# A change to a kernel

A Trainium2 kernel in raw Bass. Each change is traced through the code before it is run; then its result is given, and at the end why.

## The inputs

From the reference program:

~~~python
D_MODEL = 1024
BATCH = 1
SEQ = 512
DEPTH = 1
HEAD_DIM = 64
SWA_Q_HEADS = 8
SWA_KV_HEADS = 2
SWA_WINDOW = 128
FOX_HEADS = 8
BLOCK = 128
ROPE_THETA = 10000.0
N_EXPERTS = 32
TOP_K = 4
D_FF_EXPERT = D_MODEL
SWIGLU_LIMIT = 7.0
SWIGLU_ALPHA = 1.702
EPS = 1e-6
NEG = -1e30
ATTN_SCALE = HEAD_DIM ** -0.5
SWA_Q_W = SWA_Q_HEADS * HEAD_DIM
SWA_KV_W = SWA_KV_HEADS * HEAD_DIM
FOX_W = FOX_HEADS * HEAD_DIM
IN_SPLITS = (SWA_Q_W, SWA_KV_W, SWA_KV_W, FOX_W, FOX_W, FOX_W, FOX_HEADS, 2 * D_MODEL)
IN_W = SWA_Q_W + 2 * SWA_KV_W + 3 * FOX_W + FOX_HEADS + 2 * D_MODEL
kernel_name = "hybrid_swa_sink_fox_moe_block"
_drawn_inputs = setup_inputs
def setup_inputs(seed: int = 0) -> dict:
    key = jax.random.key(seed)
    ks = jax.random.split(key, 24)
    f32 = jnp.float32
    def nrm(k, shape, scale):
        return jax.random.normal(k, shape, f32) * scale
    L = DEPTH
    return {
        "x": nrm(ks[0], (BATCH, SEQ, D_MODEL), 1.0),
        "positions": (jnp.arange(SEQ, dtype=jnp.int32)[None, :]
                      + jax.random.randint(ks[1], (BATCH, 1), 0, 4096, dtype=jnp.int32)),
        "norm1_g": 1.0 + nrm(ks[2], (L, D_MODEL), 0.02),
        "w_in": nrm(ks[3], (L, D_MODEL, IN_W), D_MODEL ** -0.5),
        "b_forget": 3.0 + nrm(ks[4], (L, FOX_HEADS), 0.5),
        "b_gate": nrm(ks[5], (L, 2 * D_MODEL), 0.02),
        "q_norm_swa": 1.0 + nrm(ks[6], (L, HEAD_DIM), 0.02),
        "k_norm_swa": 1.0 + nrm(ks[7], (L, HEAD_DIM), 0.02),
        "sinks": nrm(ks[8], (L, SWA_Q_HEADS), 0.5),
        "q_norm_fox": 1.0 + nrm(ks[9], (L, HEAD_DIM), 0.02),
        "k_norm_fox": 1.0 + nrm(ks[10], (L, HEAD_DIM), 0.02),
        "w_o_swa": nrm(ks[11], (L, SWA_Q_W, D_MODEL), SWA_Q_W ** -0.5),
        "w_o_fox": nrm(ks[12], (L, FOX_W, D_MODEL), FOX_W ** -0.5),
        "w_out": nrm(ks[13], (L, D_MODEL, D_MODEL), D_MODEL ** -0.5),
        "norm2_g": 1.0 + nrm(ks[14], (L, D_MODEL), 0.02),
        "w_router": nrm(ks[15], (L, D_MODEL, N_EXPERTS), D_MODEL ** -0.5),
        "b_router": nrm(ks[16], (L, N_EXPERTS), 0.01),
        "w_gate_up": nrm(ks[17], (L, N_EXPERTS, D_MODEL, 2 * D_FF_EXPERT), D_MODEL ** -0.5),
        "b_gate_up": nrm(ks[18], (L, N_EXPERTS, 2 * D_FF_EXPERT), 0.01),
        "w_down": nrm(ks[19], (L, N_EXPERTS, D_FF_EXPERT, D_MODEL), D_FF_EXPERT ** -0.5),
        "b_down": nrm(ks[20], (L, N_EXPERTS, D_MODEL), 0.01),
    }
def setup_inputs(seed=0):
    import zlib
    import numpy as np
    out = dict(_drawn_inputs(seed))
    spreads = {}
    factors = {'b_gate': 4.408,
     'q_norm_swa': 3.457,
     'k_norm_swa': 3.969,
     'sinks': 31.057,
     'k_norm_fox': 3.563,
     'b_gate_up': 8.0,
     'b_down': 8.0}
    for name, (base, spread) in spreads.items():
        noise = np.random.default_rng([zlib.crc32(name.encode()), seed]).standard_normal(out[name].shape)
        drawn = base * np.exp(spread * noise) if base else spread * noise
        out[name] = __import__('jax').numpy.asarray(drawn.astype(out[name].dtype))
    for name, factor in factors.items():
        out[name] = (out[name] * factor).astype(out[name].dtype)
    return out
~~~

## The kernel

This version passes the check below. Parts that the changes do not touch are left out, as marked.

~~~python
from contextlib import ExitStack
import numpy as np
import concourse.bass as bass
from concourse import mybir
F32 = mybir.dt.float32
F32R = mybir.dt.float32r
BF16 = mybir.dt.bfloat16
I32 = mybir.dt.int32
ALU = mybir.AluOpType
ACT = mybir.ActivationFunctionType
AX = mybir.AxisListType
P = 128
HD = 64
ROPE_THETA = 10000.0
TOP_K = 4
LIMIT = 7.0
ALPHA = 1.702
EPS = 1e-6
NEG = -1e30
SCALE = HD ** -0.5
GW = 256
GROUP = 32
N_GROUPS = 3
SLOTS = GROUP * N_GROUPS
MAGIC = 12582912.0
TWO_PI = 2.0 * np.pi
# ... lines 27 to 29 left out
def bc(ap, axis, n):
    new = ap.unsqueeze(axis)
    shape = list(new.shape)
    shape[axis] = n
    return new.broadcast_to(shape)
def hybrid_block(nc, x, positions, norm1_g, w_in, b_forget, b_gate, q_norm_swa, k_norm_swa, sinks,
                 q_norm_fox, k_norm_fox, w_o_swa, w_o_fox, w_out, norm2_g, w_router, b_router,
                 w_gate_up, b_gate_up, w_down, b_down, out):
    T, D = x.shape[1:]
    NB, KD = T // P, D // P
    HF = b_forget.shape[1]
    HQ = sinks.shape[1]
    QW, FW = HQ * HD, HF * HD
    KV = (w_in.shape[2] - QW - 3 * FW - HF - 2 * D) // (2 * HD)
    KVW = KV * HD
    QKV = QW + 2 * KVW + 3 * FW
    E, F = w_gate_up.shape[1], w_down.shape[2]
    F2 = 2 * F
    assert (NB, KD, HQ, HF, KV, E, F, QKV) == (4, 8, 8, 8, 2, 32, 1024, 2304)
    KA, VA, QF = QW, QW + KVW, QW + 2 * KVW
    KF, VF = QF + FW, QF + 2 * FW
    FL, GATE = QKV, QKV + HF
    SWA_H, FOX_H = HQ + KV, 2 * HF
    N_QKV, N_GATE, N_O, N_OUT = QKV // GW, 2 * D // GW, D // GW, D // GW
    N_WIDE = N_QKV // 2
    QKV_OUT = N_WIDE + N_QKV % 2
    KH = KD // 2
    G_GATE, G_O = N_QKV, N_QKV + N_GATE
    G_OUT = G_O + N_O
    G_END = G_OUT + N_OUT
    SMALL, N_SMALL = 2 * GROUP, E // 2
    MAX_EXTRA = T * TOP_K // SMALL - 1
    LEVELS = -(-T // SMALL) - 1
    ITEMS = 2 * E + 2
    PAIRS = E // 2 - 1
    MAX_PAIRS = PAIRS + -(-MAX_EXTRA // 2)
# ... lines 66 to 70 left out
    with ExitStack() as ctx:
# ... lines 72 to 75 left out
            def __init__(self, size):
                self.start, self.end = Region.top, Region.top + size
                self.at = self.start
                Region.top = self.end
                assert self.end <= nc.sbuf_usable_end, (self.end, nc.sbuf_usable_end)
            def rewind(self, offset=0):
                self.at = self.start + offset
            def put(self, name, shape, dt=F32):
                size = int(np.prod(shape[1:])) * (2 if dt == BF16 else 4)
                t = nc.alloc_sbuf_tensor_at(name, shape, dt, offset=self.at)
                Region.offset[name] = self.at
                self.at += (size + 31) // 32 * 32
                assert self.at <= self.end, (name, self.at - self.end)
                return t
        def in_place_of(old, name, shape, dt=F32):
            return nc.alloc_sbuf_tensor_at(name, shape, dt, offset=Region.offset[old])
        K = 1024
# ... lines 93 to 121 left out
        x_tok = xreg.put("x_tok", [P, NB, D])
# ... lines 123 to 140 left out
        xg = r2.put("xg", [SLOTS, D])
        xT = r2.put("xT", [P, KD, SLOTS])
# ... lines 143 to 164 left out
        HN = SWA_H + FOX_H
        ident = const.put("ident", [P, P])
# ... lines 167 to 190 left out
        g2_near = const.put("g2_near", [P, KD])
# ... lines 192 to 226 left out
        put_even, put_even_b = in_place_of("upto", "put_even", [P, T], F32R), in_place_of("c_rows", "put_even_b", [P, T], F32R)
        put_odd = in_place_of("w_rt", "put_odd", [P, T], F32R)
# ... lines 229 to 275 left out
        gu_tok = r1.put("gu_tok", [P, N_GROUPS, F // 2])
        act_g = r1.put("act_g", [P, KD, SLOTS])
        act_u = r1.put("act_u", [P, KD, SLOTS])
        act_s = r1.put("act_s", [P, KD, SLOTS])
        gate_all = r1.put("gate_all", [P, ITEMS, 2])
        ps = ctx.enter_context(nc.psum_tensor("ps", [P, 8, 512], F32))
        xT_a = ps[:, 6, 0:5 * SLOTS].rearrange("p (k s) -> p k s", k=5)
        xT_b = ps[:, 7, 0:3 * SLOTS].rearrange("p (k s) -> p k s", k=3)
        list_v = ps[:, 3, 0:10].rearrange("p (a n) -> p a n", a=2)
        cnt_col, order_row, big_ps = ps[0:E, 4, 64:65], ps[0:1, 0, 0:E], ps[:, 0, E:2 * E]
        extra_ps = ps[:, 3, 128:128 + 3 * E].rearrange("p (a x) -> p a x", a=3)
        h2_dram = nc.dram_tensor("h2_dram", (T, D), F32, kind="Internal").ap()
        x_v = x[0].rearrange("(c p) d -> p c d", p=P)
        w_in_v = w_in[0].rearrange("(k p) n -> p k n", p=P)
        w_oa_v = w_o_swa[0].rearrange("(k p) n -> p k n", p=P)
# ... lines 291 to 294 left out
        def sem(name):
            return ctx.enter_context(nc.semaphore(name))
# ... lines 297 to 323 left out
        h2_ready, h2_stored = sem("h2_ready"), sem("h2_stored")
# ... lines 325 to 334 left out
        row_sum, gates_step = sem("row_sum"), sem("gates_step")
        sel_ready, list_ps, idx_ready, xg_in = sem("sel_ready"), sem("list_ps"), sem("idx_ready"), sem("xg_in")
        xT_ps, xT_ready = sem("xT_ps"), sem("xT_ready")
        gu_used = [sem(f"gu_used{q}") for q in range(KD // 2)]
        bank_done, rows_kept, gu_turned, gu_out = sem("bank_done"), sem("rows_kept"), sem("gu_turned"), sem("gu_out")
        g_ready, u_ready, sig_ready, gs_ready = sem("g_ready"), sem("u_ready"), sem("sig_ready"), sem("gs_ready")
        a_ready = sem("a_ready")
        dn_used = [sem(f"dn_used{j}") for j in (0, 1)]
        y_high, y_kept, put_ready = sem("y_high"), sem("y_kept"), sem("put_ready")
        sums_ps, sums_added, out_done = sem("sums_ps"), sem("sums_added"), sem("out_done")
        row_copied, turn = sem("row_copied"), sem("turn")
        x_raw, token_ready = sem("x_raw"), sem("token_ready")
        def groups(i):
            return N_GROUPS - i % 2
        def groups_before(i):
            return 3 * i - i // 2
        def lists_before(i):
            return 2 * i - i // 2
        def counted(per_pair, at, pair):
            return at if pair is None else pair * per_pair + at
        def gu_chunk(k):
            return gu_head[:, k, :] if k < 6 else gu_tail[:, k - 6, :]
        def dn_chunk(i, j):
            return (dn_odd0, dn_odd1)[j][:, :] if i % 2 else dn_even[:, j, :]
        def every_second(t):
            return slice(t // 2 * 2 * P + t % 2, (t // 2 + 1) * 2 * P, 2)
        def every_fourth(t):
            return slice(t // 4 * 4 * P + t % 4, (t // 4 + 1) * 4 * P, 4)
        units = [(c, b, h) for c in reversed(range(NB)) for b in (0, 1) for h in range(8)]
        NU = len(units)
        NP = NU // 2
        QKT = [(s, j) for s in range(4) for j in range((HQ // 2, KV, HF // 2, HF // 2)[s])]
        QKT_BANK = (4, 5, 2, 3)
        def turned(s, j):
            bank = ps[:, QKT_BANK[QKT.index((s, j)) % 4], :]
            return (qaT, kaT, qfT, kfT)[s][:, j, :], bank, (1.0, 1.0, g_fx[:, 0:1], g_fx[:, 1:2])[s]
        def width(n):
            c, fox, _ = units[n]
            return (c + 1) * P if fox else min(c + 1, 2) * P
        block = ctx.enter_context(nc.Block())
        @block.sync
        def _(sp):
            for c in range(NB):
                sp.dma_start(x_tok[:, c, :], x_v[:, c, :]).then_inc(x_in[c], 16)
            for g in range(G_END):
                if g >= 2:
# ... lines 381 to 385 left out
                elif g < G_O:
                    c0 = g * GW if g < G_GATE else GATE + (g - G_GATE) * GW
                    sp.dma_start(dst, w_in_v[:, :, c0:c0 + GW]).then_inc(s, 16)
                elif g < G_OUT:
                    c0 = (g - G_O) * GW
                    sp.dma_start(dst[:, 0:4], w_oa_v[:, :, c0:c0 + GW]).then_inc(s, 16)
                    sp.dma_start(dst[:, 4:8], w_ob_v[:, :, c0:c0 + GW]).then_inc(s, 16)
                else:
                    c0 = (g - G_OUT) * GW
                    sp.dma_start(dst, w_out_v[:, :, c0:c0 + GW]).then_inc(s, 16)
                if g == 0:
                    sp.dma_start(wfl[:, :, 0:HF], w_in_v[:, :, FL:FL + HF]).then_inc(wfl_in, 16)
# ... lines 398 to 412 left out
            def load_gu(e, q):
                src = w_gu_v[e, q] if isinstance(e, int) else w_gu_v[bass.ds(e, 1), q].rearrange("a p n -> (a p) n")
                two = gu_head[:, 2 * q:2 * q + 2, :] if q < 3 else gu_tail[:, :, :]
                sp.dma_start(two.rearrange("p a n -> p (a n)"), src).then_inc(gu_in[q], 16)
            def load_dn(e, i, j):
                src = w_dn_v[e, j] if isinstance(e, int) else w_dn_v[bass.ds(e, 1), j].rearrange("a p n -> (a p) n")
                sp.dma_start(dn_chunk(i, j), src).then_inc(dn_in[i % 2][j], 16)
# ... lines 420 to 434 left out
            e1 = sp.value_load(experts[0:1, 1:2], min_val=0, max_val=E - 1)
            sp.wait_ge(xg_in, 16)
            for j in (0, 1):
                load_dn(e1, 1, j)
            def gu_free(q, i, pair=None):
                if q < KD // 2 - 1:
                    sp.wait_ge(gu_used[q], counted(2, i, pair))
                else:
                    sp.wait_ge(bank_done, counted(5, groups_before(i), pair))
# ... lines 444 to 464 left out
            def then(ins):
                steps[0] += 1
                ins.then_inc(pool_step, 1)
                pool.wait_ge(pool_step, steps[0])
# ... lines 469 to 527 left out
            def gather(i):
                n = 2 * GROUP if i % 2 else SLOTS
                g.indirect_dma_start(out=xg[0:n, :], out_offset=None, in_=h2_dram[:, :],
                                     in_offset=bass.IndirectOffsetOnAxis(ap=idx_g[0:n, 0:1], axis=0)).then_inc(xg_in, 16)
            def put(table, n):
                g.tensor_scalar(table[:, :], token_of[:, :], put_row[:, n:n + 1], None, ALU.is_equal).then_inc(put_ready, 1)
# ... lines 534 to 584 left out
            def split_high(g):
                act.wait_ge(stage_in[g % 2], stage_waits[g])
                if g >= 2:
                    act.wait_ge(group_done, g - 1)
                sc.copy(st_h[:, g % 2], st_w[:, g % 2]).then_inc(split_hi, 1)
# ... lines 590 to 646 left out
            def keep_even_turned(m):
                act.wait_ge(pT_ps, m + 1)
                if m >= 2:
                    act.wait_ge(pv_done, m - 1)
                sc.copy(pT_sb[:, 0, 0:width(m)], ps[:, 4, 0:width(m)]).then_inc(pT_even, 1)
# ... lines 652 to 674 left out
            def keep_odd(k):
                act.wait_ge(h2T_ps, k + 1)
                sc.activation(h2T[:, k, :], ps[:, 5, :], ACT.Identity,
                              scale=vcol[:, 8 + k:9 + k]).then_inc(h2T_out[1], 1)
# ... lines 679 to 697 left out
            def keep_rows(i, pair=None):
                if i > 0:
                    act.wait_ge(gu_turned, counted(5, groups_before(i), pair))
                for n in range(groups(i)):
                    act.wait_ge(bank_done, counted(5, groups_before(i) + n + 1, pair))
                    sc.copy(gu_tok[:, n, :], ps[:, n, :]).then_inc(rows_kept, 1)
            def sigmoid(i, pair=None):
                s = slice(0, groups(i) * GROUP)
                act.wait_ge(g_ready, counted(2, i + 1, pair))
                if i > 0:
                    act.wait_ge(gs_ready, counted(2, i, pair))
                sc.activation(act_s[:, :, s], act_g[:, :, s], ACT.Sigmoid, scale=ALPHA).then_inc(sig_ready, 1)
            def weigh(i, pair=None):
                col = slice(i, i + 1) if pair is None else bass.ds(pair * 2 + i, 1)
                act.wait_ge(dn_used[1], counted(2, i + 1, pair))
                for a in (0,) if i % 2 else (0, 1):
                    ins = sc.activation(y_hi[i % 2 * 2 + a][:, :], ps[:, 4 + a, :], ACT.Identity,
                                        scale=gate_all[:, col, a:a + 1].rearrange("p a n -> p (a n)"))
                ins.then_inc(y_high, 1)
# ... lines 717 to 731 left out
        def _(dve):
            v = nc.vector
            steps = [0]
            def then(ins):
                steps[0] += 1
                ins.then_inc(dve_step, 1)
                dve.wait_ge(dve_step, steps[0])
            def split_low(g):
                dve.wait_ge(split_hi, g + 1)
                v.tensor_tensor(st_l[:, g % 2], st_w[:, g % 2], st_h[:, g % 2].bitcast(F32),
                                ALU.subtract).then_inc(split_lo, 1)
# ... lines 743 to 859 left out
            def finish_block(u):
                c, b, _ = units[8 * u]
                dve.wait_ge(probs, 8 * u + 8)
                sums = den[:, 8 * u:8 * u + 8]
                if b == 0:
                    dve.wait_ge(snk_exp, u // 2 + 1)
                    then(v.tensor_tensor(sums, sums, snk[:, :], ALU.add))
                then(v.reciprocal(rden[:, 8 * u:8 * u + 8], sums))
                dve.wait_ge(pv_done, 8 * u + 8)
                v.tensor_tensor(o_tok[:, c, b * QW:(b + 1) * QW].rearrange("p (h d) -> p h d", d=HD),
                                ps[:, 6 + b, :].rearrange("p (h d) -> p h d", d=HD),
                                bc(rden[:, 8 * u:8 * u + 8], 2, HD), ALU.mult).then_inc(o_out, 1)
# ... lines 872 to 899 left out
            def merge_low(j):
                dve.wait_ge(m_hi, j + 1)
                v.tensor_tensor(mT_l[:, j, :], merge_s[:, j % 2, :], mT_h[:, j, :].bitcast(F32),
                                ALU.subtract).then_inc(m_ready, 1)
# ... lines 904 to 923 left out
            def keep_even(k):
                dve.wait_ge(h2T_ps, k + 1)
                v.tensor_scalar(h2T[:, k, :], ps[:, 4, :], vcol[:, 8 + k:9 + k], None, ALU.mult).then_inc(h2T_out[0], 1)
# ... lines 927 to 954 left out
            least = bc(top8[:, :, TOP_K - 1], 2, E)
            v.tensor_tensor(r_ex[:, :, :], lg[:, :, :], bc(top8[:, :, 0], 2, E), ALU.subtract).then_inc(r_shifted, 1)
            v.tensor_tensor(r_eq[:, :, :], lg[:, :, :], least, ALU.is_equal)
            then(v.tensor_tensor(r_gt[:, :, :], lg[:, :, :], least, ALU.is_gt))
# ... lines 959 to 977 left out
            def item(i, pair):
                return slice(i, i + 1) if pair is None else bass.ds(pair * 2 + i, 1)
            def choose(i, e, pair=None):
                n = 1 if i % 2 else 2
                for c in range(NB):
                    ins = v.tensor_scalar(sel[:, c, 0:n], slot_of[:, 0:n, :], first_place[:, item(i, pair)],
                                          slot_tab[:, c, e], ALU.add, ALU.is_equal)
                ins.then_inc(sel_ready, 1)
            def pick(i, e, pair=None):
                dve.wait_ge(list_ps, counted(2, i, pair))
                v.tensor_copy(row_now[:, :, :], row_tab[:, :, bass.ds(e, 1), :].rearrange("p c a t -> p c (a t)"))
                choose(i, bass.ds(e, 1), pair)
            def keep_gates(i, pair=None):
                n = 1 if i % 2 else 2
                own_gates = gate_all[:, item(i, pair), 0:n].rearrange("p a n -> p (a n)")
                then_gates(v.tensor_reduce(own_gates, list_v[:, 0:n, 2:5], AX.X, ALU.add), i, 1, pair)
                then_gates(v.scalar_tensor_tensor(out=own_gates, in0=place_of[:, 0:n], scalar=low_place[:, item(i, pair)],
                                                  in1=own_gates, op0=ALU.is_ge, op1=ALU.mult), i, 2, pair)
                v.scalar_tensor_tensor(out=own_gates, in0=place_of[:, 0:n], scalar=end_place[:, item(i, pair)],
                                       in1=own_gates, op0=ALU.is_lt, op1=ALU.mult)
            def then_gates(ins, i, step, pair):
                ins.then_inc(gates_step, 1)
                dve.wait_ge(gates_step, counted(4, 2 * i + step, pair))
            def index(i, pair=None):
                n = 1 if i % 2 else 2
                dve.wait_ge(list_ps, counted(2, i + 1, pair))
                if i > 0:
                    dve.wait_ge(xg_in, counted(32, 16 * i, pair))
                v.tensor_reduce(row_f[:, 0:n], list_v[:, 0:n, 0:2], AX.X, ALU.add).then_inc(row_sum, 1)
                dve.wait_ge(row_sum, counted(2, i + 1, pair))
                v.tensor_copy(idx_g[0:2 * GROUP, :], row_f[0:2 * GROUP, 0:1])
                if i % 2 == 0:
                    v.tensor_copy(idx_g[2 * GROUP:SLOTS, :], row_f[2 * GROUP:SLOTS, 1:2])
                v.tensor_copy(row_all[:, item(i, pair), 0:n].rearrange("p a n -> p (a n)"), row_f[:, 0:n]).then_inc(idx_ready, 1)
            def move_first_rows():
                dve.wait_ge(x_raw, 1)
                v.tensor_tensor(xT[:, 0:5, :], xT_a, bc(g2_near[:, 0:5], 2, SLOTS), ALU.mult)
                v.tensor_tensor(xT[:, 5:KD, :], xT_b, bc(g2_near[:, 5:KD], 2, SLOTS), ALU.mult).then_inc(xT_ready, 1)
            def turn_rows(i, pair=None):
                rows = slice(0, groups(i) * GROUP)
                dve.wait_ge(xg_in, counted(32, 16 * i + 16, pair))
                dve.wait_ge(bank_done, counted(5, groups_before(i), pair))
                near = xg[:, :].rearrange("s (k p a) -> s p k a", p=P, a=2)
                for n in range(groups(i)):
                    s = slice(n * GROUP, (n + 1) * GROUP)
                    for q in range(4):
                        r = slice(q * GROUP, (q + 1) * GROUP)
                        ins = v.transpose(xT[r, :, s].rearrange("r (k a) s -> r k a s", a=2),
                                          near[s, r].rearrange("s p k a -> s k a p"))
                ins.then_inc(x_raw, 1)
                dve.wait_ge(x_raw, counted(2, i + 1, pair))
                v.tensor_tensor(xT[:, :, rows], xT[:, :, rows], bc(g2_near[:, :], 2, groups(i) * GROUP), ALU.mult).then_inc(xT_ready, 1)
            def activate(i, e, pair=None):
                at = bgu[:, e, :] if isinstance(e, int) else bgu[:, bass.ds(e, 1), :].rearrange("p a j -> p (a j)")
                rows = slice(0, groups(i) * GROUP)
                if i > 0:
                    dve.wait_ge(a_ready, counted(2, i, pair))
                for n in range(groups(i)):
                    s = slice(n * GROUP, (n + 1) * GROUP)
                    halves = ps[:, n, :].rearrange("p (a k s) -> p a k s", a=2, s=GROUP)
                    dve.wait_ge(gu_turned, counted(5, groups_before(i) + n + 1, pair))
                    v.tensor_tensor(act_g[:, :, s], halves[:, 0], bc(at[:, 0:KD], 2, GROUP), ALU.add)
                    ins = v.tensor_tensor(act_u[:, :, s], halves[:, 1], bc(at[:, KD:2 * KD], 2, GROUP), ALU.add)
                ins.then_inc(gu_out, 1)
                dve.wait_ge(gu_out, counted(2, i + 1, pair))
                v.tensor_scalar(act_g[:, :, rows], act_g[:, :, rows], LIMIT, None, ALU.min).then_inc(g_ready, 1)
                v.tensor_scalar(act_u[:, :, rows], act_u[:, :, rows], LIMIT, -LIMIT, ALU.min, ALU.max).then_inc(u_ready, 1)
                dve.wait_ge(sig_ready, counted(2, i + 1, pair))
                v.tensor_tensor(act_g[:, :, rows], act_g[:, :, rows], act_s[:, :, rows], ALU.mult).then_inc(gs_ready, 1)
                dve.wait_ge(gs_ready, counted(2, i + 1, pair))
                dve.wait_ge(u_ready, counted(2, i + 1, pair))
                if i > 0:
                    dve.wait_ge(dn_used[1], counted(2, i, pair))
                v.scalar_tensor_tensor(out=aT[:, :, rows], in0=act_u[:, :, rows], scalar=1.0, in1=act_g[:, :, rows],
                                       op0=ALU.add, op1=ALU.mult).then_inc(a_ready, 1)
            def keep_low(i, pair=None):
                col = slice(i, i + 1) if pair is None else bass.ds(pair * 2 + i, 1)
                dve.wait_ge(y_high, counted(2, i + 1, pair))
                for a in (0,) if i % 2 else (0, 1):
                    n = i % 2 * 2 + a
                    ins = v.scalar_tensor_tensor(out=y_lo[n][:, :], in0=ps[:, 4 + a, :],
                                                 scalar=gate_all[:, col, a:a + 1].rearrange("p a n -> p (a n)"),
                                                 in1=y_hi[n][:, :].bitcast(F32), op0=ALU.mult, op1=ALU.subtract)
                ins.then_inc(y_kept, 1)
            def add_sums(c, n):
                dve.wait_ge(sums_ps, n)
                v.tensor_tensor(x_tok[:, c, :], x_tok[:, c, :], ps[:, 6:8, :].rearrange("p h n -> p (h n)"),
                                ALU.add).then_inc(sums_added, 1)
            def add_bias(c):
                for m in (2 * c, 2 * c + 1):
                    n0 = m % 2 * 512
                    dve.wait_ge(bdn_ps, m + 1)
                    v.tensor_tensor(x_tok[:, c, n0:n0 + 512], x_tok[:, c, n0:n0 + 512], ps[:, 4 + m % 2, :],
                                    ALU.add).then_inc(bdn_out, 1)
            dve.wait_ge(slots_ready, 1)
            choose(0, slice(0, 1))
            then(v.reciprocal(zsum[:, :], zsum[:, :]))
            v.tensor_tensor(r_gt[:, :, :], r_ex[:, :, :], bc(zsum[:, :], 2, E), ALU.mult).then_inc(gates_ready, 1)
            index(0)
            dve.wait_ge(cnt_ps, 1)
# ... lines 1078 to 1095 left out
            dve.wait_ge(h2_stored, 16 * NB)
            keep_gates(0)
            add_bias(0)
            dve.wait_ge(order_ready, 1)
            e = dve.value_load(experts[0:1, 1:2], min_val=0, max_val=E - 1)
            pick(1, e)
            move_first_rows()
            then(v.scalar_tensor_tensor(out=cnt[:, :], in0=big_row[:, :], scalar=-1.0 * GROUP, in1=cnt[:, :],
                                        op0=ALU.mult, op1=ALU.add))
            then(v.tensor_tensor(over[:, :, :], bc(cnt[:, :], 2, LEVELS), bc(levels[:, :], 1, E), ALU.is_gt))
            then(v.tensor_reduce(ext[:, :], over[:, :, :], AX.X, ALU.add))
            then(v.tensor_tensor_scan(ext_in[:, :], ext[:, :], zeros[:, :], 0.0, ALU.add, ALU.add))
            then(v.tensor_tensor(ext_ex[:, :], ext_in[:, :], ext[:, :], ALU.subtract))
# ... lines 1109 to 1141 left out
            add_bias(3)
            dve.wait_ge(bdn_out, 8)
            dve.sem_inc(y_kept, 1)
            dve.sem_inc(sums_added, 1)
            index(2)
            keep_gates(2)
            turn_rows(1)
            activate(0, 0)
            n_pairs = dve.value_load(pairs[0:1, 0:1], min_val=PAIRS, max_val=MAX_PAIRS)
            with dve.Fori(0, n_pairs) as pair:
                for i in (1, 2):
                    e = dve.value_load(experts[0:1, bass.ds(pair * 2 + i, 1)], min_val=0, max_val=E - 1)
                    later = dve.value_load(experts[0:1, bass.ds(pair * 2 + (i + 2), 1)], min_val=0, max_val=E - 1)
                    pick(i + 2, later, pair)
                    if i == 2:
                        for c in range(NB):
                            add_sums(c, pair * 4 + (c + 1))
                    index(i + 2, pair)
                    keep_gates(i + 2, pair)
                    turn_rows(i + 1, pair)
                    activate(i, e, pair)
                    keep_low(i - 1, pair)
            keep_low(0, n_pairs)
            for c in range(NB):
                add_sums(c, n_pairs * 4 + (c + 1))
            e = dve.value_load(experts[0:1, bass.ds(n_pairs * 2 + 1, 1)], min_val=0, max_val=E - 1)
            activate(1, e, n_pairs)
            keep_low(1, n_pairs)
            for c in range(NB):
                dve.wait_ge(sums_added, n_pairs * 4 + (c + 2))
                add_sums(c, n_pairs * 4 + (c + 5))
        @block.tensor
        def _(pe):
            pe.wait_ge(ident_done, 1)
            pe.wait_ge(rows_in, 64)
            pe.transpose(ps[:, 6, 0:32], vec_rows[:, :], ident[0:32, 0:32]).then_inc(rows_ps, 1)
            for j in range(2 * KD):
                ins = pe.transpose(ps[:, 7, j * E:(j + 1) * E], bgu_rows[:, every_fourth(j)], ident[0:E, 0:E])
            ins.then_inc(rows_ps, 1)
            for k in range(KD):
# ... lines 1182 to 1187 left out
                ins.then_inc(hT_ps, 1)
            def rows_times_group(dst, xh, xl, wh, wl, waits):
                n = xh.shape[1]
                for k in range(n):
                    if waits:
                        pe.wait_ge(m_ready, k + 1)
                    pe.matmul(dst, xh[:, k], wh[:, k], start=(k == 0), stop=False)
                    pe.matmul(dst, xh[:, k], wl[:, k], start=False, stop=False)
                    ins = pe.matmul(dst, xl[:, k], wh[:, k], start=False, stop=(k == n - 1))
                return ins
            def group_times_rows(dst, wh, wl, xh, xl):
                n = wh.shape[1]
                for k in range(n):
                    pe.matmul(dst, wh[:, k], xh[:, k], start=(k == 0), stop=False)
                    pe.matmul(dst, wh[:, k], xl[:, k], start=False, stop=False)
                    ins = pe.matmul(dst, wl[:, k], xh[:, k], start=False, stop=(k == n - 1))
                return ins
            def token_group(bank, buffer, xh, xl, waits=False):
                for c in range(NB):
                    dst = ps[:, bank + c // 2, c % 2 * GW:(c % 2 + 1) * GW]
                    s = slice(c * P, (c + 1) * P)
                    ins = rows_times_group(dst, xh[:, :, s], xl[:, :, s], st_h[:, buffer], st_l[:, buffer],
                                           waits and c == 0)
                ins.then_inc(group_done, 1)
            def wide_half(w, half):
                k0 = half * KH
                for c in range(NB):
# ... lines 1215 to 1225 left out
            for w in range(N_WIDE):
                if w >= 2:
                    pe.wait_ge(group_out, w - 1)
                for half in (0, 1):
                    pe.wait_ge(split_lo, 2 * w + half + 1)
                    wide_half(w, half)
            pe.wait_ge(wfl_ready, 1)
# ... lines 1233 to 1245 left out
            def gate_group(b):
                for d in (0, 1):
                    s = slice(d * P, (d + 1) * P)
                    ins = group_times_rows(ps[:, 2 * b + d, :], st_h[:, b, :, s], st_l[:, b, :, s], hT_h, hT_l)
                ins.then_inc(group_done, 1)
# ... lines 1251 to 1303 left out
            def unit_transposes(n):
                pe.wait_ge(probs, n + 1)
                if n >= 2:
                    pe.wait_ge((pT_even, pT_odd)[n % 2], n // 2)
                for kb in range(width(n) // P):
                    ins = pe.transpose(ps[:, 4 + n % 2, kb * P:(kb + 1) * P], p_sb[:, n % 4, kb * P:(kb + 1) * P], ident[:, :])
                ins.then_inc(pT_ps, 1)
            def unit_values(n):
                c, fox, h = units[n]
                u, nk = n // 8, width(n) // P
                pe.wait_ge((pT_even, pT_odd)[n % 2], n // 2 + 1)
                if n % 8 == 0 and u >= 2:
                    pe.wait_ge(o_out, u - 1)
                v0 = VF + h * HD if fox else VA + h // (HQ // KV) * HD
                for kb in range(nk):
                    ins = pe.matmul(ps[:, 6 + fox, h * HD:(h + 1) * HD], pT_sb[:, n % 2, kb * P:(kb + 1) * P],
                                    tok[:, c + 1 - nk + kb, v0:v0 + HD], start=(kb == 0), stop=(kb == nk - 1))
                ins.then_inc(pv_done, 1)
# ... lines 1322 to 1354 left out
            def turn_x1(m):
                pe.wait_ge(x1_ready, m + 1)
                for k in (2 * m, 2 * m + 1):
                    if k >= 2:
                        pe.wait_ge(h2T_out[k % 2], k // 2)
                    for c in range(NB):
                        ins = pe.transpose(ps[:, 4 + k % 2, c * P:(c + 1) * P], x_tok[:, c, k * P:(k + 1) * P], ident[:, :])
                    ins.then_inc(h2T_ps, 1)
            def route(m):
                for half in (0, 1):
                    pe.wait_ge(h2T_out[half], m + 1)
                if m % 2 == 0:
                    return
                for k in range(2 * m - 2, 2 * m + 2):
                    rows = slice(k % 4 * E, (k % 4 + 1) * E)
                    ins = pe.matmul(ps[rows, 6, :], w_rt[:, k, :], h2T[:, k, :], start=(m == 1), stop=(m == N_OUT - 1))
                if m == N_OUT - 1:
                    ins.then_inc(lgT_ps, 1)
# ... lines 1373 to 1389 left out
            def keep_warm(n):
                for _ in range(n):
                    pe.matmul(ps[:, 2, :], ones_b[:, :], warm_b[:, :], start=True, stop=True)
# ... lines 1393 to 1411 left out
            def lists(i, pair=None):
                pe.wait_ge(sel_ready, counted(2, i + 1, pair))
                if i > 0:
                    pe.wait_ge(idx_ready, counted(2, i, pair))
                for a in (0,) if i % 2 else (0, 1):
                    for c in range(NB):
                        ins = pe.matmul(list_v[:, a, :], sel[:, c, a, :], row_now[:, c, :], start=(c == 0), stop=(c == NB - 1))
                ins.then_inc(list_ps, 1)
            def turn_first_rows():
                pe.wait_ge(xg_in, 16)
                for k in range(KD):
                    dst = xT_a[:, k, :] if k < 5 else xT_b[:, k - 5, :]
                    ins = pe.transpose(dst, xg[:, every_second(k)], ident[0:SLOTS, 0:SLOTS])
                ins.then_inc(x_raw, 1)
            def sums(parts, c, pair, n):
                pe.wait_ge(sums_added, n)
                for at, (table, y) in enumerate(parts):
                    for half in (y_hi[y], y_lo[y]):
                        for h in (0, 1):
                            rows = slice(h * HD, (h + 1) * HD)
                            ins = pe.matmul(ps[:, 6 + h, :], table[rows, c * P:(c + 1) * P], half[rows, :],
                                            start=(at == 0 and half is y_hi[y]),
                                            stop=(at == len(parts) - 1 and half is y_lo[y]))
                return ins
            def pair_sums(c, pair):
                if c == 0:
                    pe.wait_ge(y_kept, pair * 2 + 2)
                    pe.wait_ge(put_ready, pair * 3 + 3)
                ins = sums(((put_odd, 2), (put_even, 0), (put_even_b, 1)), c, pair, pair * 4 + (c + 1))
                ins.then_inc(sums_ps, 1)
            def bias_rows(c):
                pe.wait_ge(gateT_ready, 1)
                pe.wait_ge(b_dn_in, 2 * 16 * NB)
                for m in (2 * c, 2 * c + 1):
                    if m >= 2:
                        pe.wait_ge(bdn_out, m - 1)
                    pe.matmul(ps[:, 4 + m % 2, :], gateT[c * E:(c + 1) * E, :],
                              b_dn[m % 2][c * E:(c + 1) * E, :], start=True, stop=True).then_inc(bdn_ps, 1)
            def gate_up(i, pair=None):
                pe.wait_ge(xT_ready, counted(2, i + 1, pair))
                if i > 0:
                    pe.wait_ge(gu_out, counted(2, i, pair))
                for k in range(KD):
                    if k % 2 == 0:
                        pe.wait_ge(gu_in[k // 2], counted(32, i * 16 + 16, pair))
                    for n in range(groups(i)):
                        for j in range(4):
                            ins = pe.matmul(ps[j * GROUP:(j + 1) * GROUP, n, :], xT[:, k, n * GROUP:(n + 1) * GROUP],
                                            gu_chunk(k)[:, j * 512:(j + 1) * 512], start=(k == 0), stop=(k == KD - 1))
                        if k == KD - 1:
                            ins.then_inc(bank_done, 1)
                    if k % 2 and k < KD - 1:
                        ins.then_inc(gu_used[k // 2], 1)
                    if i == 2 and k % 2:
                        pair_sums(k // 2, pair)
                    if i == 0 and k == 1:
                        lists(1)
                    if i == 0 and k in (2, 4, 5):
                        bias_rows((k + 1) // 2)
                    if i == 0 and k == 3:
                        extras()
            def extras():
                pe.wait_ge(extra_ready, 1)
                pe.wait_ge(gates_step, 3)
                for a, col in enumerate((x_expert, x_first, x_low)):
                    ins = pe.matmul(extra_ps[:, a, :], col[:, :].broadcast_to([E, P]), eyes[0:E, :], start=True, stop=True)
                ins.then_inc(extra_ps_done, 1)
            def turn_gate_up(i, pair=None):
                for n in range(groups(i)):
                    pe.wait_ge(rows_kept, counted(5, groups_before(i) + n + 1, pair))
                    out_v = ps[:, n, :].rearrange("p (j c s) -> p c j s", j=4, c=4)
                    for c in range(4):
                        ins = pe.transpose(out_v[:, c], gu_tok[:, n, every_fourth(c)], ident[:, :])
                    ins.then_inc(gu_turned, 1)
            def down(i, pair=None):
                pe.wait_ge(a_ready, counted(2, i + 1, pair))
                pe.wait_ge(y_kept, counted(2, i + 1, pair))
                for j in (0, 1):
                    pe.wait_ge(dn_in[i % 2][j], counted(16, i // 2 * 16 + 16, pair))
                    for k in range(4):
                        for u in range(4):
                            ins = pe.matmul(ps[u * GROUP:(u + 1) * GROUP, 4, :],
                                            aT[:, 4 * j + k, u % 2 * GROUP:(u % 2 + 1) * GROUP],
                                            dn_chunk(i, j)[:, k * D + u // 2 * 512:k * D + (u // 2 + 1) * 512],
                                            start=(j == 0 and k == 0), stop=(j == 1 and k == 3))
                    if i % 2 == 0:
                        for k in (0, 2):
                            for u in range(4):
                                ku = k + u % 2
                                ins = pe.matmul(ps[u * GROUP:(u + 1) * GROUP, 5, :], aT[:, 4 * j + ku, 2 * GROUP:],
                                                dn_chunk(i, j)[:, ku * D + u // 2 * 512:ku * D + (u // 2 + 1) * 512],
                                                start=(j == 0 and k == 0), stop=(j == 1 and k == 2))
                    ins.then_inc(dn_used[j], 1)
# ... lines 1505 to 1510 left out
            pe.wait_ge(gates_ready, 1)
            pe.transpose(ps[:, 5, 0:P], r_gt[:, :, :].rearrange("p c e -> p (c e)"), ident[:, :]).then_inc(gateT_ps, 1)
            keep_warm(4)
            pe.wait_ge(ranked, 1)
            pe.matmul(order_row, tok_f[0:E, 0:1], at_place[:, :], start=True, stop=True)
            pe.matmul(big_ps, big_col[:, :].broadcast_to([E, P]), eyes[0:E, :], start=True, stop=True).then_inc(order_ps, 1)
            keep_warm(4)
            pe.wait_ge(rows0_ready, 1)
            pe.wait_ge(idx_ready, 1)
            for a in (0, 1):
                for c in range(NB):
                    ins = pe.matmul(list_v[:, a, 2:5], sel[:, c, a, :], row_tab[:, c, 0, 2:5], start=(c == 0), stop=(c == NB - 1))
            ins.then_inc(gates0_ps, 1)
            bias_rows(0)
            keep_warm(6)
            turn_first_rows()
            keep_warm(6)
            gate_up(0)
            lists(2)
            turn_gate_up(0)
            pe.wait_ge(items_ready, 1)
            n_pairs = pe.value_load(pairs[0:1, 0:1], min_val=PAIRS, max_val=MAX_PAIRS)
            with pe.Fori(0, n_pairs) as pair:
                for i in (1, 2):
                    gate_up(i, pair)
                    lists(i + 2, pair)
                    turn_gate_up(i, pair)
                    down(i - 1, pair)
            down(0, n_pairs)
            gate_up(1, n_pairs)
            for c in range(NB):
                pair_sums(c, n_pairs)
            turn_gate_up(1, n_pairs)
            down(1, n_pairs)
            pe.wait_ge(y_kept, n_pairs * 2 + 3)
            pe.wait_ge(put_ready, n_pairs * 3 + 4)
            for c in range(NB):
                sums(((put_odd, 2),), c, n_pairs, n_pairs * 4 + (c + 5)).then_inc(sums_ps, 1)
_INS = ["x", "positions", "norm1_g", "w_in", "b_forget", "b_gate", "q_norm_swa", "k_norm_swa", "sinks",
        "q_norm_fox", "k_norm_fox", "w_o_swa", "w_o_fox", "w_out", "norm2_g", "w_router", "b_router",
        "w_gate_up", "b_gate_up", "w_down", "b_down"]
def kernel(**inputs):
    import numpy as _np
    import concourse.bacc as _bacc
# ... lines 1555 to 1557 left out
    for name in _INS:
        a = _np.ascontiguousarray(inputs[name])
        arrays[f"in_{name}_dram"] = a
        args.append(nc.dram_tensor(f"in_{name}_dram", a.shape, mybir.dt.from_np(a.dtype), kind="ExternalInput").ap())
    args.append(nc.dram_tensor("out_0_dram", inputs["x"].shape, F32, kind="ExternalOutput").ap())
# ... lines 1563 to 1566 left out
~~~

## The check

Each version is built for the chip and then run in the instruction-level simulator with its race detector on. The run must end, and the outputs must be finite and agree with the reference within bounds. A version can fail by a data race, a semaphore race, a deadlock, NaN or inf, wrong values, a read of memory that it has not written, or a refusal by the build. The simulator fills memory that was never written with NaN and refuses most reads of bytes that still belong to an earlier tile. The race detector takes semaphore waits and drains, with what follows from them, as order. Queue order serves between TensorE's matmuls and transposes, except in the row-tile case below; on another engine it does not order a compute instruction's write after an earlier compute instruction's read, whatever the distance. It also counts as data races, when nothing orders them, two engines on one PSUM bank and 32-partition quadrant, reads included; two matmuls from different row tiles of one tiling mode into one bank and quadrant; and two Pool instructions in which different Q7 cores both read or both write the same 16 partitions, the cores being counted from each operand's start partition. A wait on an engine's compute instruction covers its earlier compute instructions. Most reads of SBUF or PSUM bytes last written under another tensor's name are refused, padding included.

## Change 1, to the kernel above

~~~diff
--- before.py
+++ after.py
@@ -279,9 +279,11 @@
         act_s = r1.put("act_s", [P, KD, SLOTS])
         gate_all = r1.put("gate_all", [P, ITEMS, 2])
         ps = ctx.enter_context(nc.psum_tensor("ps", [P, 8, 512], F32))
+        SUM_STEPS = (1, 3, 5, 6)
+        SUM_BANKS = (slice(3, 6, 2), slice(0, 2), slice(2, 7, 4), slice(4, 8, 3))
         xT_a = ps[:, 6, 0:5 * SLOTS].rearrange("p (k s) -> p k s", k=5)
         xT_b = ps[:, 7, 0:3 * SLOTS].rearrange("p (k s) -> p k s", k=3)
-        list_v = ps[:, 3, 0:10].rearrange("p (a n) -> p a n", a=2)
+        list_v = ps[:, 7, 320:330].rearrange("p (a n) -> p a n", a=2)
         cnt_col, order_row, big_ps = ps[0:E, 4, 64:65], ps[0:1, 0, 0:E], ps[:, 0, E:2 * E]
         extra_ps = ps[:, 3, 128:128 + 3 * E].rearrange("p (a x) -> p a x", a=3)
         h2_dram = nc.dram_tensor("h2_dram", (T, D), F32, kind="Internal").ap()
@@ -342,7 +344,7 @@
         dn_used = [sem(f"dn_used{j}") for j in (0, 1)]
         y_high, y_kept, put_ready = sem("y_high"), sem("y_kept"), sem("put_ready")
         sums_ps, sums_added, out_done = sem("sums_ps"), sem("sums_added"), sem("out_done")
-        row_copied, turn = sem("row_copied"), sem("turn")
+        row_copied, turn, rows_seen = sem("row_copied"), sem("turn"), sem("rows_seen")
         x_raw, token_ready = sem("x_raw"), sem("token_ready")
         def groups(i):
             return N_GROUPS - i % 2
@@ -1009,24 +1011,12 @@
                 if i % 2 == 0:
                     v.tensor_copy(idx_g[2 * GROUP:SLOTS, :], row_f[2 * GROUP:SLOTS, 1:2])
                 v.tensor_copy(row_all[:, item(i, pair), 0:n].rearrange("p a n -> p (a n)"), row_f[:, 0:n]).then_inc(idx_ready, 1)
-            def move_first_rows():
-                dve.wait_ge(x_raw, 1)
-                v.tensor_tensor(xT[:, 0:5, :], xT_a, bc(g2_near[:, 0:5], 2, SLOTS), ALU.mult)
-                v.tensor_tensor(xT[:, 5:KD, :], xT_b, bc(g2_near[:, 5:KD], 2, SLOTS), ALU.mult).then_inc(xT_ready, 1)
-            def turn_rows(i, pair=None):
+            def move_rows(i, pair=None):
                 rows = slice(0, groups(i) * GROUP)
-                dve.wait_ge(xg_in, counted(32, 16 * i + 16, pair))
-                dve.wait_ge(bank_done, counted(5, groups_before(i), pair))
-                near = xg[:, :].rearrange("s (k p a) -> s p k a", p=P, a=2)
-                for n in range(groups(i)):
-                    s = slice(n * GROUP, (n + 1) * GROUP)
-                    for q in range(4):
-                        r = slice(q * GROUP, (q + 1) * GROUP)
-                        ins = v.transpose(xT[r, :, s].rearrange("r (k a) s -> r k a s", a=2),
-                                          near[s, r].rearrange("s p k a -> s k a p"))
-                ins.then_inc(x_raw, 1)
                 dve.wait_ge(x_raw, counted(2, i + 1, pair))
-                v.tensor_tensor(xT[:, :, rows], xT[:, :, rows], bc(g2_near[:, :], 2, groups(i) * GROUP), ALU.mult).then_inc(xT_ready, 1)
+                v.tensor_tensor(xT[:, 0:5, rows], xT_a[:, :, rows], bc(g2_near[:, 0:5], 2, groups(i) * GROUP), ALU.mult)
+                v.tensor_tensor(xT[:, 5:KD, rows], xT_b[:, :, rows], bc(g2_near[:, 5:KD], 2, groups(i) * GROUP),
+                                ALU.mult).then_inc(xT_ready, 1)
             def activate(i, e, pair=None):
                 at = bgu[:, e, :] if isinstance(e, int) else bgu[:, bass.ds(e, 1), :].rearrange("p a j -> p (a j)")
                 rows = slice(0, groups(i) * GROUP)
@@ -1059,10 +1049,10 @@
                                                  scalar=gate_all[:, col, a:a + 1].rearrange("p a n -> p (a n)"),
                                                  in1=y_hi[n][:, :].bitcast(F32), op0=ALU.mult, op1=ALU.subtract)
                 ins.then_inc(y_kept, 1)
-            def add_sums(c, n):
+            def add_sums(c, n, banks=SUM_BANKS[0]):
                 dve.wait_ge(sums_ps, n)
-                v.tensor_tensor(x_tok[:, c, :], x_tok[:, c, :], ps[:, 6:8, :].rearrange("p h n -> p (h n)"),
-                                ALU.add).then_inc(sums_added, 1)
+                v.tensor_tensor(x_tok[:, c, :].rearrange("p (h n) -> p h n", h=2), x_tok[:, c, :].rearrange("p (h n) -> p h n", h=2),
+                                ps[:, banks, :], ALU.add).then_inc(sums_added, 1)
             def add_bias(c):
                 for m in (2 * c, 2 * c + 1):
                     n0 = m % 2 * 512
@@ -1099,7 +1089,7 @@
             dve.wait_ge(order_ready, 1)
             e = dve.value_load(experts[0:1, 1:2], min_val=0, max_val=E - 1)
             pick(1, e)
-            move_first_rows()
+            move_rows(0)
             then(v.scalar_tensor_tensor(out=cnt[:, :], in0=big_row[:, :], scalar=-1.0 * GROUP, in1=cnt[:, :],
                                         op0=ALU.mult, op1=ALU.add))
             then(v.tensor_tensor(over[:, :, :], bc(cnt[:, :], 2, LEVELS), bc(levels[:, :], 1, E), ALU.is_gt))
@@ -1145,7 +1135,7 @@
             dve.sem_inc(sums_added, 1)
             index(2)
             keep_gates(2)
-            turn_rows(1)
+            move_rows(1)
             activate(0, 0)
             n_pairs = dve.value_load(pairs[0:1, 0:1], min_val=PAIRS, max_val=MAX_PAIRS)
             with dve.Fori(0, n_pairs) as pair:
@@ -1158,7 +1148,7 @@
                             add_sums(c, pair * 4 + (c + 1))
                     index(i + 2, pair)
                     keep_gates(i + 2, pair)
-                    turn_rows(i + 1, pair)
+                    move_rows(i + 1, pair)
                     activate(i, e, pair)
                     keep_low(i - 1, pair)
             keep_low(0, n_pairs)
@@ -1169,7 +1159,7 @@
             keep_low(1, n_pairs)
             for c in range(NB):
                 dve.wait_ge(sums_added, n_pairs * 4 + (c + 2))
-                add_sums(c, n_pairs * 4 + (c + 5))
+                add_sums(c, n_pairs * 4 + (c + 5), SUM_BANKS[c])
         @block.tensor
         def _(pe):
             pe.wait_ge(ident_done, 1)
@@ -1417,19 +1407,23 @@
                     for c in range(NB):
                         ins = pe.matmul(list_v[:, a, :], sel[:, c, a, :], row_now[:, c, :], start=(c == 0), stop=(c == NB - 1))
                 ins.then_inc(list_ps, 1)
-            def turn_first_rows():
-                pe.wait_ge(xg_in, 16)
+            def turn_rows(i, pair=None):
+                pe.wait_ge(xg_in, counted(32, 16 * i + 16, pair))
+                if i > 0:
+                    pe.wait_ge(xT_ready, counted(2, i, pair))
+                pe.sem_inc(rows_seen, 1)
+                n = groups(i) * GROUP
                 for k in range(KD):
-                    dst = xT_a[:, k, :] if k < 5 else xT_b[:, k - 5, :]
-                    ins = pe.transpose(dst, xg[:, every_second(k)], ident[0:SLOTS, 0:SLOTS])
+                    dst = xT_a[:, k, 0:n] if k < 5 else xT_b[:, k - 5, 0:n]
+                    ins = pe.transpose(dst, xg[0:n, every_second(k)], ident[0:n, 0:n])
                 ins.then_inc(x_raw, 1)
-            def sums(parts, c, pair, n):
+            def sums(parts, c, n, banks=SUM_BANKS[0]):
                 pe.wait_ge(sums_added, n)
                 for at, (table, y) in enumerate(parts):
                     for half in (y_hi[y], y_lo[y]):
                         for h in (0, 1):
                             rows = slice(h * HD, (h + 1) * HD)
-                            ins = pe.matmul(ps[:, 6 + h, :], table[rows, c * P:(c + 1) * P], half[rows, :],
+                            ins = pe.matmul(ps[:, banks, :][:, h], table[rows, c * P:(c + 1) * P], half[rows, :],
                                             start=(at == 0 and half is y_hi[y]),
                                             stop=(at == len(parts) - 1 and half is y_lo[y]))
                 return ins
@@ -1437,7 +1431,7 @@
                 if c == 0:
                     pe.wait_ge(y_kept, pair * 2 + 2)
                     pe.wait_ge(put_ready, pair * 3 + 3)
-                ins = sums(((put_odd, 2), (put_even, 0), (put_even_b, 1)), c, pair, pair * 4 + (c + 1))
+                ins = sums(((put_odd, 2), (put_even, 0), (put_even_b, 1)), c, pair * 4 + (c + 1))
                 ins.then_inc(sums_ps, 1)
             def bias_rows(c):
                 pe.wait_ge(gateT_ready, 1)
@@ -1447,7 +1441,7 @@
                         pe.wait_ge(bdn_out, m - 1)
                     pe.matmul(ps[:, 4 + m % 2, :], gateT[c * E:(c + 1) * E, :],
                               b_dn[m % 2][c * E:(c + 1) * E, :], start=True, stop=True).then_inc(bdn_ps, 1)
-            def gate_up(i, pair=None):
+            def gate_up(i, pair=None, last=False):
                 pe.wait_ge(xT_ready, counted(2, i + 1, pair))
                 if i > 0:
                     pe.wait_ge(gu_out, counted(2, i, pair))
@@ -1462,8 +1456,8 @@
                             ins.then_inc(bank_done, 1)
                     if k % 2 and k < KD - 1:
                         ins.then_inc(gu_used[k // 2], 1)
-                    if i == 2 and k % 2:
-                        pair_sums(k // 2, pair)
+                    if (i == 2 or last) and k in SUM_STEPS:
+                        pair_sums(SUM_STEPS.index(k), pair)
                     if i == 0 and k == 1:
                         lists(1)
                     if i == 0 and k in (2, 4, 5):
@@ -1486,6 +1480,8 @@
             def down(i, pair=None):
                 pe.wait_ge(a_ready, counted(2, i + 1, pair))
                 pe.wait_ge(y_kept, counted(2, i + 1, pair))
+                if i == 0:
+                    pe.wait_ge(sums_added, counted(4, 1, pair))
                 for j in (0, 1):
                     pe.wait_ge(dn_in[i % 2][j], counted(16, i // 2 * 16 + 16, pair))
                     for k in range(4):
@@ -1523,10 +1519,11 @@
             ins.then_inc(gates0_ps, 1)
             bias_rows(0)
             keep_warm(6)
-            turn_first_rows()
+            turn_rows(0)
             keep_warm(6)
             gate_up(0)
             lists(2)
+            turn_rows(1)
             turn_gate_up(0)
             pe.wait_ge(items_ready, 1)
             n_pairs = pe.value_load(pairs[0:1, 0:1], min_val=PAIRS, max_val=MAX_PAIRS)
@@ -1534,18 +1531,17 @@
                 for i in (1, 2):
                     gate_up(i, pair)
                     lists(i + 2, pair)
+                    turn_rows(i + 1, pair)
                     turn_gate_up(i, pair)
                     down(i - 1, pair)
             down(0, n_pairs)
-            gate_up(1, n_pairs)
-            for c in range(NB):
-                pair_sums(c, n_pairs)
+            gate_up(1, n_pairs, last=True)
             turn_gate_up(1, n_pairs)
             down(1, n_pairs)
             pe.wait_ge(y_kept, n_pairs * 2 + 3)
             pe.wait_ge(put_ready, n_pairs * 3 + 4)
             for c in range(NB):
-                sums(((put_odd, 2),), c, n_pairs, n_pairs * 4 + (c + 5)).then_inc(sums_ps, 1)
+                sums(((put_odd, 2),), c, n_pairs * 4 + 5, SUM_BANKS[c]).then_inc(sums_ps, 1)
 _INS = ["x", "positions", "norm1_g", "w_in", "b_forget", "b_gate", "q_norm_swa", "k_norm_swa", "sinks",
         "q_norm_fox", "k_norm_fox", "w_o_swa", "w_o_fox", "w_out", "norm2_g", "w_router", "b_router",
         "w_gate_up", "b_gate_up", "w_down", "b_down"]
~~~

### Trace

**Step 1. The hunks.**
1. Adds `SUM_STEPS` and `SUM_BANKS` = banks (3,5), (0,1), (2,6), (4,7); `list_v` moves from bank 3 to `ps[:, 7, 320:330]`.
2. Adds semaphore `rows_seen`.
3. DVE `turn_rows` and `move_first_rows` become `move_rows(i)`, reading `xT_a` (bank 6) and `xT_b` (bank 7). The DVE waits on `xg_in` and `bank_done` go.
4. `add_sums` reads `ps[:, banks, :]`, by default banks 3 and 5.
5. Three DVE call sites become `move_rows`; the final `add_sums` takes `SUM_BANKS[c]`.
6. PE `turn_rows(i)` waits on `xg_in` and `xT_ready`, increments `rows_seen`, transposes into banks 6 and 7, increments `x_raw`.
7. `sums` writes `ps[:, banks, :][:, h]`; `pair_sums` drops an argument.
8. `gate_up` gains `last`; pair sums run at k = 1, 3, 5, 6.
9. `down(0)` waits on `sums_added`.
10. PE call sites: `turn_rows(0)`, `turn_rows(1)`, `turn_rows(i + 1, pair)` after `lists`; the tail sums wait `n_pairs * 4 + 5`.

**Step 2. Operands.** `xT_b` spans columns 0 to 287 of bank 7 (3 × 96) and `list_v` spans 320 to 329: disjoint bytes, same bank, all 128 partitions. For odd i, n = 64: input `xg[0:64, 128 columns]`, output [128, 64], identity 64 × 64. `move_rows(1)` reads only columns 0:64, which were just written. Each sums matmul writes 512 fp32 into one bank. `add_sums` has one PSUM input with a free step of 2, 1, 4 or 3 banks inside the partition. All names are views of `ps`. No refusal follows from these lines.

**Step 3. `rows_seen`.** The name is new, so every use is in the diff: one `pe.sem_inc(rows_seen, 1)` and no wait. It orders nothing.

**Step 4. Removed waits.** Can `move_rows(i+1)` overwrite `xT` while `gate_up(i)` reads it, now that the `bank_done` wait is gone? It waits `x_raw >= counted(2, i + 2, pair)`, raised by a transpose that PE issues after `gate_up(i)`, and a wait on an engine's compute instruction covers its earlier compute instructions. Closed. The `xg_in` wait moved to PE with the same value. `x_raw` still rises once per item (1, 2, then two per pair). The Pool lines that call `gather` are left out.

**Step 5. Banks 6 and 7, transposes against `move_rows`.** `turn_rows(1)` waits `xT_ready >= 1`, raised by the last read of `move_rows(0)`. Pair 0: `turn_rows(2)` waits 2, `turn_rows(3)` waits 3; pair p waits 2p+2 and 2p+3. Each value is the previous `move_rows`. `lists(i+2)` writes bank 7 after `gate_up(i)` waited `xT_ready >= counted(2, i + 1, pair)`, and `move_rows(i+1)` waits for an `x_raw` issued after that `lists`. Both sides are ordered.

**Step 6. Bank 7, transposes against the readers of `list_v`.** PE order: `lists(2)`, `turn_rows(1)`. DVE order: `index(2)`, `keep_gates(2)`, `move_rows(1)`.
- `index(2)` waits `list_ps >= 3` and `xg_in >= 32`, then `v.tensor_reduce(row_f[:, 0:n], list_v[:, 0:n, 0:2], ...)` reads bank 7.
- `keep_gates(2)` then reads `list_v[:, 0:n, 2:5]`, also bank 7.
- `turn_rows(1)` waits `xg_in >= 32` and `xT_ready >= 1`, then for k = 5, 6, 7 writes `xT_b[:, k - 5, 0:64]` in bank 7.

Do the transposes follow the reads? `xT_ready = 1` comes from `move_rows(0)`, long before `index(2)`. `xg_in = 32` cannot depend on `index(2)`, because `index(2)` itself waits for that value; no left-out Pool wait can supply the order without a cycle. PE has no printed wait on `idx_ready`, `row_sum` or `gates_step` between `lists(2)` and the transposes.

Do the reads follow the transposes? `list_ps = 3` is raised before them. The first DVE wait on `x_raw >= 2` is in `move_rows(1)`, after both reads. In the passing version DVE itself raised that value later, so the unchanged left-out DVE lines cannot wait for it.

The Trainium skill, "PSUM — Partial Sum Buffer", states that a TensorE write and a VectorE read on the same bank and quadrant collide even at disjoint columns, and that the guard must be per bank and quadrant. The check counts the same pair as a data race. Both engines are released by the same `xg_in` value, and nothing orders them: a bank conflict.

**Step 7. The same pair in the loop.** Pair 0, i = 1: `turn_rows(2)` waits `xg_in >= 48`; `index(3)` waits `counted(32, 48, 0) = 48`. i = 2: both wait 64. Pair p: 32p+48 and 32p+64 on both engines. The conflict repeats in every trip, the last included.

**Step 8. An earlier instance.** The gates matmuls write `list_v[:, a, 2:5]`, `keep_gates(0)` reads it, and `turn_rows(0)` writes bank 7 after `bias_rows(0)` (m = 0, 1, no `bdn_out` wait) and `xg_in >= 16`. No printed line orders that read against those transposes. The waits before `gather(0)` are left out, so this one stays possible only; it would be the same class of fault.

**Step 9. Banks 3 and 5 for pair sums.** Bank 5 is written by `down(0, pair)` and read by `weigh(0)` and `keep_low(0)`. `pair_sums(0)` waits `y_kept >= 2p + 2`: the initial 1, two per earlier pair, then `keep_low(0, p)`, which waited on `y_high`. In the other direction `down(0)` waits `sums_added >= 4p + 1`, all adds of pair p−1 (for p = 0, the increment after `bdn_out >= 8`). `down(1)` writes bank 4 only. Block c waits `4p + c + 1`, the add of the previous block. Row tile h = 0 always writes bank 3 and h = 1 bank 5. The reader of `extra_ps` in bank 3 is left out. The printed counts hold.

**Step 10. Progress.** `turn_rows(i+1)` needs gather i+1, whose indices come from `index(i+1)`, issued one step earlier. At k = 6 of `gate_up(2)` PE waits for the third add; DVE reaches `add_sums` after `pick(4)`, which needs only `list_ps` from `lists(3)`. In `gate_up(1, n, last=True)` DVE runs `keep_low(0, n)`, then the adds, then `activate(1)`, matching PE's order. No cycle appears before the access in step 6.

**Step 11. Tail.** All four sums wait `4n + 5`, the last pair add, which frees banks 3 and 5. Banks 0 and 1 were last read by `activate(1, n)`, covered by `a_ready` in `down(1)`. Bank 4 is covered by `y_kept >= 2n + 3`, which also follows DVE's last reads of banks 2, 6 and 7. The four pairs are disjoint, each bank has one row tile, and each add waits its own `sums_ps` value `4n + c + 5`.

**Step 12. Forecast.** The counts, the new sum banks and the tail are ordered, and no operand looks illegal. The fault that is certain on every schedule is step 6: PE's transposes into `xT_b` and DVE's reads of `list_v` share bank 7 with no order, first at `turn_rows(1)` against `index(2)` and `keep_gates(2)`. Step 8 may be reported earlier and is the same kind. The version is expected to fail with a data race, a PSUM bank conflict.

Verdict before the run: it fails with a data race (chance of passing: 4 in 100).

### Result

The version failed with a data race.

~~~text
PsumBankConflict: PSUM bank conflict (core 0): PE WRITE(ps) and the earlier DVE READ(ps) both use PSUM bank 7, partitions 0-31, and nothing orders them: the earlier instruction is DVE instruction #369 and engine PE is only synchronized with DVE instructions through #366.
Prior Instruction I-2160 : DVE TensorReduce wait:S[h2_stored]>=64 out=[dt.float32@gate_all_213_set:[[132, 128], [1, 2]]] in=[dt.float32@ps_set+3906:[[4096, 128], [5, 2], [1, 3]]] op=AluOpType.add axis=AxisListType.X  update:S[gates_step]++1
Current Instruction I-5206 :  PE Matmult out=[dt.float32@ps_set+3584:[[4096, 128], [1, 96]]] in=[dt.float32@ident_103_set:[[128, 96], [1, 96]], dt.float32@xg_81_set+513:[[1024, 96], [2, 128]]] start_tensor_calc=True stop_tensor_calc=True is_transpose=True tile_size=(128, 128) tile_position=(0, 0) 
~~~

## Trying a fix

Step 8: offset 3906 is `list_v` column 322 in `keep_gates(0)`; 3584 and xg+513 are `turn_rows(0)` at k = 5, both bank 7. Steps 6 and 7 repeat it. `list_v` must leave bank 7; returning it to bank 3 requires `lists(4)` to follow the pair adds.

~~~diff
--- before.py
+++ after.py
@@ -284,5 +284,5 @@
         xT_a = ps[:, 6, 0:5 * SLOTS].rearrange("p (k s) -> p k s", k=5)
         xT_b = ps[:, 7, 0:3 * SLOTS].rearrange("p (k s) -> p k s", k=3)
-        list_v = ps[:, 7, 320:330].rearrange("p (a n) -> p a n", a=2)
+        list_v = ps[:, 3, 0:10].rearrange("p (a n) -> p a n", a=2)
         cnt_col, order_row, big_ps = ps[0:E, 4, 64:65], ps[0:1, 0, 0:E], ps[:, 0, E:2 * E]
         extra_ps = ps[:, 3, 128:128 + 3 * E].rearrange("p (a x) -> p a x", a=3)
@@ -1402,4 +1402,6 @@
             def lists(i, pair=None):
                 pe.wait_ge(sel_ready, counted(2, i + 1, pair))
+                if i == 4:
+                    pe.wait_ge(sums_added, counted(4, 5, pair))
                 if i > 0:
                     pe.wait_ge(idx_ready, counted(2, i, pair))
~~~

Bank 7 keeps only the transposes. In bank 3, `pair_sums(0)` waits for `keep_low(0)`, which follows `keep_gates(3)`, or `keep_gates(4)` in the tail. `lists(4)` now waits 4p + 5, raised by the fourth add, whose sums end at k = 6 before it, so no cycle appears. The left-out gather waits and `extra_ps` reader remain the main risk. Chance of passing: 84 in 100.

The patched version passed the check.

The run confirms the patch under the check; it was not run on a chip. It cures the fault by separating the banks, and `lists(4)` needs its new wait. "Bank 7 keeps only the transposes" is false: the tail's `SUM_BANKS[3]` sums and add also use it. "`list_v` must leave bank 7" is too strong: a PE wait for the reads of `keep_gates`, placed before the transposes, would order this pair too. The patch gives up the move of `list_v` and the overlap of `lists(4)` with the pair adds. No run tested either hunk alone.

## Why change 1 failed

The deciding rule is from the Trainium skill, "PSUM — Partial Sum Buffer": a TensorE write and a VectorE read on one bank and quadrant collide even at disjoint columns. Before the change `list_v` sat in bank 3, and after the first item VectorE turned the rows itself, in SBUF. On a chip, whenever the two accesses overlap, status 1004 and mostly wrong data for the reader follow; that overlap is not run.

The trace in hindsight. Step 6 found the cause, and step 8 named the reported pair. Step 8 called it "possible only" because of the left-out waits before `gather(0)`; the message settles that those waits give no order. Step 12 is false in "first at `turn_rows(1)` against `index(2)` and `keep_gates(2)`", though it allowed for an earlier report. The instances of steps 6 and 7 were not reported, because the run stopped earlier; the patched version does not have them, since `list_v` is no longer in bank 7. The check passed the tail of step 11 in the patched version; its banks are not run on a chip.

To carry over. When a PSUM view moves into a bank that TensorE also writes, list every VectorE or ScalarE read or write of the view, the first pre-loop call included, and find for each a wait or a chain of waits that orders it against each TensorE write to the same bank and 32-partition quadrant; disjoint columns do not help.
